# A change to a kernel

A Trainium2 kernel in raw Bass. Each change is traced through the code before it is run; then its result is given, and at the end why.

## The inputs

From the reference program:

~~~python
D_MODEL = 1024
BATCH = 1
SEQ = 256
DEPTH = 2
N_A = DEPTH // 2
N_B = DEPTH - N_A
HEAD_DIM = 64
CHUNK = 128
N_SG = 12
SG_WIDTH = N_SG * HEAD_DIM
DIL_PAIRS = ((128, 1), (512, 4), (2048, 16))
HEADS_PER_DIL = 4
N_DIL_HEADS = HEADS_PER_DIL * len(DIL_PAIRS)
DIL_Q_WIDTH = N_DIL_HEADS * HEAD_DIM
DIL_OUT_WIDTH = HEADS_PER_DIL * HEAD_DIM
N_MEM = 256
MEM_HEADS = 4
MEM_WIDTH = MEM_HEADS * HEAD_DIM
N_EXPERTS = 16
N_EXPERT_GROUPS = 4
EXPERTS_PER_GROUP = N_EXPERTS // N_EXPERT_GROUPS
TOP_K = 2
D_EXPERT = 1024
MOE_BLOCK = 128
ALPHA = (2 * DEPTH) ** 0.25
BETA = (8 * DEPTH) ** -0.25
LN_EPS = 1e-5
ATT_SCALE = 1.0 / math.sqrt(HEAD_DIM)
RET_HEADS = 8
RET_DK = 64
RET_DV = 128
RET_CHUNK = 128
RET_THETA = 10000.0
DSA_HEADS = 8
DSA_DIM = 64
ROT_DIM = DSA_DIM // 4
ROPE_THETA = 500000.0
IDX_HEADS = 4
IDX_DIM = 64
TOPK_MAX = 256
Q_BLOCK = 128
RWKV_HEADS = 8
RWKV_DIM = 64
DECAY_LORA = 64
AAA_LORA = 64
GATE_LORA = 128
RWKV_GN_EPS = 64e-5
D_FF = 2816
RMS_EPS = 1e-6
def setup_inputs(seed=0):
    out = dict(first_inputs(seed))
    for name, value in second_inputs(seed + 1).items():
        if name != "x":
            out[name + "_2"] = value
    return out
def setup_inputs(seed=0):
    import zlib
    import numpy as np
    out = dict(_drawn_inputs(seed))
    spreads = {}
    factors = {'sg_ln_g': 7.659,
     'sg_ln_b': 3.231,
     'norm_ffa_2': 2.7,
     'rwkv_w2_2': 8.0,
     'rwkv_a0_2': 2.848,
     'rwkv_k_k_2': 26.378,
     'rwkv_k_a_2': 5.21,
     'rwkv_ln_w_2': 16.819,
     'rwkv_ln_b_2': 23.986,
     'norm_ffb_2': 4.198,
     'norm_final_2': 22.842}
    for name, (base, spread) in spreads.items():
        noise = np.random.default_rng([zlib.crc32(name.encode()), seed]).standard_normal(out[name].shape)
        drawn = base * np.exp(spread * noise) if base else spread * noise
        out[name] = __import__('jax').numpy.asarray(drawn.astype(out[name].dtype))
    for name, factor in factors.items():
        out[name] = (out[name] * factor).astype(out[name].dtype)
    return out
~~~

## The kernel

This version passes the check below. Parts that the changes do not touch are left out, as marked.

~~~python
from contextlib import ExitStack
import math
import numpy as np
import concourse.bass as bass
from concourse import mybir
F32 = mybir.dt.float32
F32R = mybir.dt.float32r
I32 = mybir.dt.int32
ALU = mybir.AluOpType
ACT = mybir.ActivationFunctionType
AX = mybir.AxisListType
P = 128
D = 1024
KC = D // P
SEQ = 256
T = SEQ // P
LAYERS = 2
# ... lines 18 to 20 left out
DIL_HEADS, DIL_OUT = 12, 4
# ... lines 22 to 24 left out
EXPERTS, GROUPS = 16, 4
CAP = 64
# ... lines 27 to 37 left out
SCALE = 1.0 / math.sqrt(HD)
NEG = -1e30
PAD_LOW = -3e38
MARK = 3e38
# ... lines 42 to 46 left out
BANKS = 4
# ... lines 48 to 77 left out
def constants():
    f = np.float32
    i = np.arange(P)
    s, t = i[:, None], i[None, :]
    one = {}
    one["ident"] = np.eye(P, dtype=f)
# ... lines 84 to 90 stand in the diff
    one["reldist"] = (k - q).astype(f).reshape(P, -1)
    for d in DILATIONS:
        ok = (k <= q) & ((q - k) % d == 0) & ((q - k) // d <= DIL_WINDOW)
        one[f"dil{d}"] = np.where(ok, 0.0, NEG).astype(f).reshape(P, -1)
    two = {}
    two["ident"] = one["ident"]
# ... lines 97 to 113 left out
    dec = np.where(rel >= 0, np.exp(gam[None, :, None] * np.maximum(rel, 0)), 0.0) * HD ** -0.5
    two["decay"] = dec.astype(f).reshape(P, -1)
    two["causal"] = np.where(k <= q, 0.0, NEG).astype(f).reshape(P, -1)
    for name, rot, theta in (("ret", HD, 10000.0), ("rot", ROT, 500000.0)):
        inv = (f(theta) ** (-np.arange(0, rot, 2, dtype=f) / f(rot))).astype(f)
        ang = (np.arange(SEQ, dtype=f)[:, None] * inv[None, :]).astype(f)
# ... lines 120 to 125 stand in the diff
        for name, v in part.items():
            at[name] = (n, n + v.shape[1])
            n += v.shape[1]
            cols.append(np.ascontiguousarray(v, f))
        out.append((at, np.ascontiguousarray(np.concatenate(cols, 1))))
    return out
class Counter:
    def __init__(self, semaphore, step=1, start=0):
        self.semaphore, self.step, self.n, self.base = semaphore, step, start, 0
    def value(self, n):
        v = n * self.step
        return v if isinstance(self.base, int) and self.base == 0 else self.base + v
    def next(self, k=1):
        self.n += k
        return self.value(self.n)
    def peek(self):
        return self.value(self.n + 1)
class Ring:
    def __init__(self, size):
        self.size, self.n, self.rounds = size, 0, 0
    def take(self):
        place, turn = self.n % self.size, self.n // self.size
        self.n += 1
        return place, turn
    def value(self, turn, step=1):
        v = turn * step
        return v if isinstance(self.rounds, int) and self.rounds == 0 else self.rounds * step + v
def build(nc, a, out, regions=("A", "moe0", "B", "moe1", "two"), layers_two=LAYERS):
    (c1_at, _), (c2_at, _) = constants()
    NC = max(max(v[1] for v in c1_at.values()), max(v[1] for v in c2_at.values()))
    with ExitStack() as ctx:
        def sb(name, shape, dt=F32):
            return ctx.enter_context(nc.sbuf_tensor(name, shape, dt))
        def sem(name):
            return ctx.enter_context(nc.semaphore(name))
# ... lines 161 to 166 left out
        X = sb("x_tok", [P, T, D])
        XT, XH = sb_twice("x_chan", [P, KC, SEQ])
        H, H_parts = sb_twice("h_tok", [P, T, D])
        GB = sb("norm_gain_bias", [P, 2, D])
        C = sb("tables", [P, NC + 512])
        ARENA = 21760
        W, W_parts = sb_twice("arena", [P, ARENA])
        ps = ctx.enter_context(nc.psum_tensor("psum", [P, 8, 512], F32))
# ... lines 175 to 192 left out
        def tab(at, name, *shape):
            lo, hi = at[name]
            v = C[:, lo:hi]
            if shape:
                v = v.rearrange("p (a b) -> p a b", b=shape[-1])
            return v
        ident = tab(c1_at, "ident")
        def stage_semaphores(tag, slots):
            return ([sem(f"piece_full{b}{tag}") for b in range(BANKS)],
# ... lines 202 to 208 stand in the diff
        s_full, s_free, s_slot, s_acc_full, s_acc_free, s_used, s_v2p, s_a2p, s_v2a, s_a2v = SEMS["A"]
        def use(semaphores):
            nonlocal s_full, s_free, s_slot, s_acc_full, s_acc_free, s_used, s_v2p, s_a2p, s_v2a, s_a2v
            s_full, s_free, s_slot, s_acc_full, s_acc_free, s_used, s_v2p, s_a2p, s_v2a, s_a2v = semaphores
        s_aj = sem("sum_job_used")
        s_result = sem("result_in_x")
        s_nb = sem("passes_known")
        s_hi, s_split = sem("high_parts"), sem("weights_split")
        s_gates = sem("gates_full")
        s_half = sem("expert_rows_used")
        s_x, s_root_known = sem("tokens_ready"), sem("token_roots")
        s_exp = sem("sparse_exponentials")
# ... lines 221 to 230 stand in the diff
            def __init__(self, eng, name):
                self.e, self.name = eng, name
# ... lines 233 to 293 left out
            def high(self, in_h=False):
# ... lines 295 to 297 left out
                before = self.in_high.get(buf)
                self.in_high[buf] = self.jobs.n
                return buf, before
            def skip(self, k=1):
                self.pieces.n += k
            def take(self):
                return self.pieces.take()[0]
            def filled(self):
                return self.pieces.value((self.pieces.n - 1) // BANKS + 1)
            def emptied(self):
                return self.pieces.value((self.pieces.n - 1) // BANKS + 1)
            def read_out(self, n):
                return self.pieces.value(n // BANKS + 2)
# ... lines 311 to 318 left out
            def mm(self, *args, **kw):
                return nc.tensor.matmul(*args, **kw)
# ... lines 321 to 360 left out
        class Stream(Engine):
            before = None
# ... lines 363 to 376 left out
            def load(self, src, n, width):
                s, r = self.jobs.take()
                self.wait_slot(() if self.before is None else (s,))
                self.e.dma_start(ring[:, s, :n * width].rearrange("p (k n) -> p k n", n=width),
                                 src.rearrange("(k p) n -> p k n", p=P)).then_inc(s_slot[s], 16)
# ... lines 382 to 395 left out
        class Relay(Engine):
            def freed(self, jobs=1, pieces=1):
                for _ in range(pieces):
                    b, r = self.pieces.take()
                self.e.wait_ge(s_full[b], self.pieces.value(r + 1))
                self.jobs.n += jobs
                self.e.sem_inc(s_used, jobs)
            def pad(self):
# ... lines 404 to 406 left out
                if k:
                    b, r = (self.pieces.n - 1) % BANKS, (self.pieces.n - 1) // BANKS
                    self.e.wait_ge(s_full[b], self.pieces.value(r + 1))
                    self.jobs.n += k
                    self.e.sem_inc(s_used, k)
        class Lanes(Engine):
            def other_jobs(self, k):
                self.jobs.n += k
            def sync(self):
                self.e.drain()
            def pad(self, owner=False):
                while self.pieces.n % BANKS:
                    if owner:
                        b = self.take()
                        self.e.wait_ge(s_full[b], self.filled())
                        self.e.nop().then_inc(s_free[b], 1)
                    else:
# ... lines 424 to 436 stand in the diff
            elif len(shape) == 3:
                r = r.rearrange("p (a b c) -> p a b c", b=shape[1], c=shape[2])
            return r
# ... lines 440 to 446 left out
        CAT_L, X_L, MEM_H, MEM_L = (view(lo, KC, SEQ, of=W_parts) for lo in (3584, 5632, 0, 7680))
# ... lines 448 to 453 left out
        XG, PM, PG, PGT = lay(KC, P), lay(T, P), lay(T, P), lay(SEQ)
# ... lines 455 to 469 left out
        LSUM, MX, NMX, RCP = (tiny(DIL_HEADS, T) for _ in range(4))
        ST, MVAR, RSTD = tiny(T, 12, 6)[:, :, 0:4, :], tiny(T, 2), tiny(T)
        EPS, LNEPS, READY = tiny(1), tiny(1), tiny(1)
        SGB = tiny(N_SG)
        NORMS = (("ln1_g", 0), ("ln1_b", 0), ("ln1_g", 1), ("ln1_b", 1), ("ln2_g", 0), ("ln2_b", 0))
        NORM_COLS = tiny(len(NORMS) * KC)
        NORM_ROWS = sb("norm_rows", [len(NORMS) * KC, P])
# ... lines 477 to 485 stand in the diff
        LSE, LW = tiny(DIL_HEADS, T), tiny(DIL_HEADS, T)
        LM, LS4 = tiny(DIL_OUT, T), tiny(DIL_OUT, T)
        NPASS = sb("n_passes", [1, 1], I32)
        ones_t = tab(c1_at, "ones")
# ... lines 490 to 496 left out
        def flat(x):
            return x.rearrange("p a b -> p (a b)")
# ... lines 499 to 502 left out
        pe, v, s, g, sp = (Tensor(nc.tensor, "pe"), Lanes(nc.vector, "v"), Lanes(nc.scalar, "s"),
                           Relay(nc.gpsimd, "g"), Stream(nc.sync, "sp"))
# ... lines 505 to 507 left out
        def copy_channels(en, mine, dst, n_chunks, gain=None, bias=None):
            for i, c in enumerate(range(0, n_chunks, 2)):
# ... lines 510 to 515 left out
                for j in range(m):
                    src, o = ps[:, b, j * SEQ:(j + 1) * SEQ], dst[:, c + j, :]
                    if gain is not None:
# ... lines 519 to 521 left out
                        else:
                            last = nc.scalar.activation(o, src, ACT.Identity, scale=gain[:, c + j:c + j + 1],
                                                        bias=bias[:, c + j:c + j + 1])
                    elif mine:
                        last = nc.vector.tensor_copy(o, src)
# ... lines 527 to 536 stand in the diff
                        pe.e.wait_ge(s_free[b], pe.pieces.value((entry + i) // BANKS + 1))
                    for j in range(2):
                        c = 2 * i + j
                        last = nc.tensor.transpose(ps[:, b, j * SEQ + t * P:j * SEQ + (t + 1) * P],
                                                   src[:, t, c * P:(c + 1) * P], ident)
                    if t == T - 1:
                        last.then_inc(s_full[b], 1)
            return entry
        def chunk_ready(entry, k):
            if k % 2 == 0:
                pe.e.wait_ge(s_free[(entry + k // 2) % BANKS], pe.read_out(entry + k // 2))
        def pe_scores(heads, q, k, first_inc=None):
            for h in heads:
                b = pe.take()
                pe.e.wait_ge(s_free[b], pe.emptied())
# ... lines 552 to 557 left out
        def v_scores(heads, probs, bias=None, settle=True):
# ... lines 559 to 577 left out
            elif settle:
                for n in range(v.pieces.n - len(heads), v.pieces.n):
                    v.e.wait_ge(s_free[(n) % BANKS], v.read_out(n))
        def s_scores(heads, probs, bias=False):
            for h in heads:
                if bias:
# ... lines 584 to 586 left out
                    for t in range(T):
                        last = nc.scalar.activation(probs[:, h, t, :], BUF["scores"][:, i, t, :], ACT.Exp,
                                                    bias=NMX[:, h, t:t + 1], accum_out=LSUM[:, h, t:t + 1])
                    last.then_inc(s_a2v, 1)
                else:
# ... lines 592 to 594 left out
                    for t in range(T):
                        last = nc.scalar.activation(probs[:, h, t, :], ps[:, b, t * SEQ:(t + 1) * SEQ], ACT.Exp,
                                                    bias=NMX[:, h, t:t + 1], scale=SCALE,
# ... lines 598 to 606 left out
        def pe_values(heads, probs, val, out_head, first, final, bank0=4):
# ... lines 608 to 613 left out
            def values(h, i, n):
# ... lines 615 to 638 left out
        def v_norm(buf, n, eps, gain=None, bias=None):
# ... lines 640 to 677 left out
        def v_gain_and_bias(loads):
            v.e.wait_ge(s_load["gb"], 16 * loads)
            v.sync()
            for t in range(T):
                nc.vector.tensor_tensor(X[:, t, :], X[:, t, :], GB[:, 0, :], ALU.mult)
            v.sync()
            for t in range(T):
                nc.vector.tensor_tensor(X[:, t, :], X[:, t, :], GB[:, 1, :], ALU.add)
        def s_load_gb(gain, bias, n, wait=True):
# ... lines 687 to 737 left out
        def v_add_experts(l, between=None):
# ... lines 739 to 763 left out
        def pe_a():
# ... lines 765 to 767 left out
            mem, x = (MEM_H, MEM_L), (XH, X_L)
# ... lines 769 to 775 left out
            for i in range(2 * SG // BLK):
# ... lines 777 to 785 left out
                if i == 2:
                    pe.transposes([(j * P, SGW[:, 8 + j, :], P, P) for j in range(4)])
                    pe.e.wait_ge(s_load["norms"], 16 * len(NORMS))
# ... lines 789 to 792 left out
            pe.e.wait_ge(s_v2p, pe.c["v2p"].next())
            for i in range(3):
                b = pe.take()
                pe.e.wait_ge(s_free[b], pe.emptied())
# ... lines 797 to 801 left out
            pe.e.wait_ge(s_free[(q_piece) % BANKS], pe.read_out(q_piece))
# ... lines 803 to 805 left out
            pe.e.wait_ge(s_v2p, pe.c["v2p"].next())
            pe.to_channels(UG, 6)
            for n in range(3):
                pe.e.wait_ge(s_free[(pe.pieces.n - 1 - n) % BANKS], pe.read_out(pe.pieces.n - 1 - n))
            pe.e.wait_ge(s_acc_free, pe.c["accf"].peek())
# ... lines 811 to 813 left out
            for n in (pe.pieces.n - 2, pe.pieces.n - 1):
                pe.e.wait_ge(s_free[n % BANKS], pe.read_out(n))
        def s_a():
            s.e.dma_start(C[:, 0:P], a["tables1"][:, 0:P]).then_inc(s_load["ident"], 16)
            s.e.dma_start(H[:, :, :], a["mem"].rearrange("(t p) n -> p t n", p=P)).then_inc(s_load["mem"], 16)
            s.e.dma_start(X[:, :, :], a["x"].rearrange("(t p) n -> p t n", p=P)).then_inc(s_load["x"], 16)
# ... lines 820 to 842 left out
            s_part_high()
            s.skip(3)
# ... lines 845 to 850 stand in the diff
            s_root_table()
            s_part_high()
            s.skip(5)
        def v_a():
# ... lines 855 to 867 left out
            v.e.wait_ge(s_load["tables1"], 16)
# ... lines 869 to 887 left out
            v.e.wait_ge(s_load["gb"], 32)
# ... lines 889 to 908 left out
            nc.vector.nop().then_inc(s_v2p, 1)
# ... lines 910 to 914 left out
            nc.vector.tensor_tensor(CAT_L[:, 6:8, :], mem_out, f32(CAT_H[:, 6:8, :]), ALU.subtract).then_inc(s_acc_free, 1)
# ... lines 916 to 936 left out
        def sp_a():
            sp.blocks(a["w_mem_k"][0], 0, MEM_W)
            sp.e.wait_ge(s_load["mem"], 16)
            sp.blocks(a["w_mem_v"][0], 0, MEM_W)
            sp.blocks(a["w_in_a"], 0, (RAW - 2) * BLK)
            sp.e.dma_start(C[:, P:a["tables1"].shape[1]], a["tables1"][:, P:]).then_inc(s_load["tables1"], 16)
# ... lines 943 to 949 stand in the diff
            sp.blocks(a["w_in_a"], (RAW - 2) * BLK, 2 * SG + MEM_W)
            sp.blocks(a["w_mem_k"][1], 0, MEM_W)
            sp.blocks(a["w_mem_v"][1], 0, MEM_W)
            sp.blocks(a["w_out_a"], 0, D)
        slopes = [float(2.0 ** (-8.0 * (h + 1) / DIL_HEADS)) for h in range(DIL_HEADS)]
        v_block_at = {1: 1, 2: 2}
        PTR4 = view(9728, 4, T, SEQ)
        def pe_score_pair(p, q, k):
            banks = []
            for _ in range(2):
                banks.append(pe.take())
                pe.e.wait_ge(s_free[banks[-1]], pe.emptied())
# ... lines 962 to 972 left out
        def pe_value_pair(p, turned, out, val, probs):
            for n in turned:
                pe.e.wait_ge(s_free[n % BANKS], pe.read_out(n))
# ... lines 976 to 979 left out
        def pe_b():
            pe.stage("B")
            entry = pe_turn_tokens(X)
# ... lines 983 to 988 left out
            pe.e.wait_ge(s_free[q_piece % BANKS], pe.read_out(q_piece))
# ... lines 990 to 995 left out
            for n in k_pieces:
                pe.e.wait_ge(s_free[n % BANKS], pe.read_out(n))
            def score(p):
                pe_score_pair(p, lambda h: QT[rows_of(h), h // 2, :], lambda h: KT[rows_of(h), h // 2, :])
            def values(p, turned):
                if p % 2 == 0:
                    done = v_pieces[p // 2]
                    pe.e.wait_ge(s_free[done % BANKS], pe.read_out(done))
# ... lines 1004 to 1055 left out
        def s_b():
# ... lines 1057 to 1060 left out
            gain, bias = norm_col("ln2_g", 0), norm_col("ln2_b", 0)
            for c in range(0, KC, 2):
                b = s.take()
                s.e.wait_ge(s_full[b], s.filled())
                for j in range(2):
                    last = nc.scalar.activation(XH[:, c + j, :], ps[:, b, j * SEQ:(j + 1) * SEQ], ACT.Identity,
                                                scale=gain[:, c + j:c + j + 1], bias=bias[:, c + j:c + j + 1])
# ... lines 1068 to 1125 left out
        def v_b():
# ... lines 1127 to 1130 left out
            gain, bias = norm_col("ln2_g", 0), norm_col("ln2_b", 0)
# ... lines 1132 to 1235 left out
            nc.vector.tensor_tensor(flat(B_CAT_L[:, 0:2, :]), DIL_RATES[:, 0, :], flat(f32(CAT_H[:, 0:2, :])),
                                    ALU.subtract).then_inc(s_acc_free, 1)
# ... lines 1238 to 1241 left out
            nc.vector.tensor_tensor(flat(B_CAT_L[:, 2:4, :]), ps[:, 7, :], flat(f32(CAT_H[:, 2:4, :])),
                                    ALU.subtract).then_inc(s_acc_free, 1)
# ... lines 1244 to 1282 left out
            return {2: (None if l == 0 else 5, 4), 3: (2, 3)}.get(j, (None, None))
        def spare_loaded(l, i):
# ... lines 1285 to 1316 stand in the diff
                opened = [pe.take() for _ in range(2)]
                for b in opened:
                    pe.e.wait_ge(s_free[b], pe.emptied())
                return opened
            def step(j, opened, act, spares=(None, None)):
                rows = []
                for spare in spares:
# ... lines 1324 to 1327 left out
                    else:
                        pe.e.wait_ge(s_spare[spare], spare_loaded(l, spare))
# ... lines 1330 to 1341 left out
            def half_step(half, opened):
                rows = []
# ... lines 1344 to 1352 left out
            def gather(i):
                b = pe.take()
                pe.e.wait_ge(s_free[b], pe.emptied())
# ... lines 1356 to 1361 left out
            def read(piece):
                pe.e.wait_ge(s_free[piece % BANKS], pe.read_out(piece))
# ... lines 1364 to 1377 left out
            def down(last=False, first=False):
                up_piece = pe.pieces.n - 2
                pe.e.wait_ge(s_v2p, pe.c["v2p"].next())
# ... lines 1381 to 1414 left out
                for half in range(2):
                    read(down_piece + half)
# ... lines 1417 to 1422 stand in the diff
            def body(i):
                for _ in range(2):
# ... lines 1425 to 1427 left out
        def s_moe(l):
            s.stage(f"moe{l}")
            s_stds()
            copy_channels(s, 0, XT, KC, norm_col("ln1_g", l), norm_col("ln1_b", l))
            s.e.wait_ge(s_v2a, s.c["v2a"].next())
            nc.scalar.activation(flat(PR), flat(LG), ACT.Exp).then_inc(s_a2v, 1)
            if l == 0:
                s_load_rows()
            s.skip(2)
            def evict(dst):
                b = s.take()
                s.e.wait_ge(s_full[b], s.filled())
                nc.scalar.activation(dst, ps[:, b, 0:dst.shape[1]], ACT.Copy).then_inc(s_free[b], 1)
            def pair(last):
# ... lines 1442 to 1451 left out
                for t in range(T):
                    evict(PGT[:, t * P:(t + 1) * P])
                evict(YD[:, 0:512])
                if last:
# ... lines 1456 to 1462 stand in the diff
            s_load_gb(a["ln2_g"][l], a["ln2_b"][l], D, wait=False)
            def body(i):
# ... lines 1465 to 1468 left out
        def v_moe(l):
# ... lines 1470 to 1473 left out
            v_root_of(1)
            v_hat(1)
# ... lines 1476 to 1485 stand in the diff
            v.sync()
            def over_experts(x):
                return x.unsqueeze(2).broadcast_to([P, T, EXPERTS])
            nc.vector.tensor_tensor(LG[:, :, :], logits, over_experts(MX[:, 0, :]), ALU.subtract).then_inc(s_v2a, 1)
            v.sync()
            nc.vector.nop().then_inc(s_free[b], 1)
            v.e.wait_ge(s_a2v, v.c["a2v"].next())
            nc.vector.tensor_reduce(LSUM[:, 0, :], PR[:, :, :], AX.X, ALU.add)
# ... lines 1494 to 1503 stand in the diff
            nc.vector.tensor_tensor(TOP2[:, :, :], of[:, :, 0:2], of[:, :, 2:4], ALU.max)
            nc.vector.tensor_tensor(LOW2[:, :, :], of[:, :, 0:2], of[:, :, 2:4], ALU.min)
# ... lines 1506 to 1509 left out
            nc.vector.tensor_tensor(BEST[:, :], BEST[:, :], LOW2[:, :, 0], ALU.max)
            v.sync()
# ... lines 1512 to 1558 stand in the diff
                cols = bass.ds(pr * 2, 2)
                nc.vector.tensor_copy(POS2[:, :, :], PSEL[:, :, cols])
                nc.vector.tensor_copy(GT2[:, :, :], GATES[:, :, cols])
                v.sync()
                nc.vector.tensor_scalar(PSEL[:, :, cols], POS2[:, :, :], -float(CAP), None, ALU.add)
                for t in range(T):
                    for e in range(2):
                        last = nc.vector.tensor_scalar(PM[:, t, e * CAP:(e + 1) * CAP], iota, POS2[:, t, e:e + 1],
                                                       None, ALU.is_equal)
                return last
# ... lines 1569 to 1574 left out
            def evict(dst):
                b = v.take()
                v.e.wait_ge(s_full[b], v.filled())
                nc.vector.tensor_copy(dst, ps[:, b, :]).then_inc(s_free[b], 1)
            def pair(i, last):
# ... lines 1580 to 1582 left out
                else:
                    gates_in_places()
                    v.sync()
                    places(later_pair(v, i + 1)).then_inc(s_v2p, 1)
                v.skip(2)
                for half in range(2):
# ... lines 1589 to 1591 left out
                    v.e.wait_ge(s_free[gate % BANKS], v.read_out(gate))
# ... lines 1593 to 1595 left out
                evict(flat(HT[:, 4:8, :]))
                if not last:
                    evict(flat(XG[:, 4:8, :]))
                v.skip(T + 1)
                if last:
# ... lines 1601 to 1607 stand in the diff
            nc.vector.tensor_reduce(CNT[:, 4:5], CNT[:, 1:SEQ // CAP], AX.X, ALU.add)
# ... lines 1609 to 1615 stand in the diff
                    pair(i * 2 + (1 + k), False)
            loops(v, l, later_pairs(v), body)
            pair(PAIRS - 1, True)
        def g_moe(l):
            g.stage(f"moe{l}")
            g.skip(6 + 2)
            def steps_done(n, ring_jobs=2):
                for _ in range(n):
                    g.e.wait_ge(s_half, g.c["half"].next())
                    g.jobs.n += ring_jobs
                    if ring_jobs:
# ... lines 1627 to 1652 left out
        def sp_moe(l):
            sp.stage(f"moe{l}")
            used, old = sp.before
            def rows_of_expert(w, e, j, pr):
                src = a[w][l, bass.ds(pr * 2 + e, 1), j * 2 * P:(j + 1) * 2 * P, :]
                sp.e.lower_val(src.offset * 4)
                return src.rearrange("o (p k) n -> p (o k) n", p=P)
            def one(w, e, j, pr):
                sl, r = sp.jobs.take()
                src = rows_of_expert(w, e, j, pr)
                sp.wait_slot()
                sp.e.dma_start(EXPERT_ROWS[sl], src).then_inc(s_slot[sl], 16)
# ... lines 1665 to 1673 left out
            def spare(i, w, e, j):
                sp.e.dma_start(spare_rows(l)[i], rows_of_expert(w, e, j, 0)).then_inc(s_spare[i], 16)
            def spare_half(i, half, w, e, j):
                src = rows_of_expert(w, e, j, 0)[:, :, half * 512:(half + 1) * 512]
                sp.e.dma_start(spare_rows(l)[i][half], src).then_inc(s_spare[i], 16)
# ... lines 1679 to 1693 left out
            if l == 1:
                sp.e.wait_ge(SEMS["B"][3], 2)
# ... lines 1696 to 1700 left out
            spare(0, "w_gate", 0, 3)
            spare(1, "w_gate", 1, 3)
            if l == 0:
# ... lines 1704 to 1717 stand in the diff
                sp.enter(f"moe{l}", (i, 1))
                for k in range(2):
# ... lines 1720 to 1723 left out
            for half in range(2):
                for e in range(2 * PAIRS - 2, 2 * PAIRS):
                    sl, r = sp.jobs.take()
                    src = a["w_down"][l, e, 3 * 2 * P:4 * 2 * P, half * 512:(half + 1) * 512]
                    sp.wait_slot()
                    sp.e.dma_start(COLUMN_ROWS[sl], src.rearrange("(p k) n -> p k n", p=P)).then_inc(s_slot[sl], 16)
# ... lines 1730 to 1755 left out
        IS, RL, WORKD, MASK = lay(T, SEQ), lay(T, SEQ), lay(T, SEQ), lay(T, SEQ)
# ... lines 1757 to 1784 left out
        def v_rms(between=None):
# ... lines 1786 to 1792 left out
        def s_rate(t):
# ... lines 1794 to 1796 left out
            nc.scalar.activation(RSTD[:, t:t + 1], SS[:, t:t + 1], ACT.Sqrt, bias=EPS[:, :],
                                 scale=1.0 / D).then_inc(s_root_known, 1)
# ... lines 1799 to 1803 left out
        def s_part_high(in_h=False):
            sl = s.job()
            buf, before = s.high(in_h)
# ... lines 1807 to 1833 left out
        def pe_tok(act, entry=None, first_inc=None, late=None):
# ... lines 1835 to 1856 left out
        def pe_chan(act, entry=None):
# ... lines 1858 to 1867 left out
        def s_high(dst, gain, n_chunks=KC, first=0):
            for c in range(first, n_chunks, 2):
                b = s.take()
                s.e.wait_ge(s_full[b], s.filled())
                for j in range(2):
                    last = nc.scalar.activation(dst[:, c + j, :], ps[:, b, j * SEQ:(j + 1) * SEQ], ACT.Copy,
                                                scale=1.0 if gain is None else gain[:, c + j:c + j + 1])
                last.then_inc(s_a2v, 1)
        def v_low(dst, high, gain, n_chunks=KC, first=0):
# ... lines 1877 to 1890 left out
        def pe_ffn():
            entry = pe_turn_tokens(X, s_x)
# ... lines 1893 to 1945 left out
        def s_ffn(gain, ahead=None):
# ... lines 1947 to 1968 left out
        def v_ffn(gain, ahead=None):
# ... lines 1970 to 2444 left out
        def pe_headsum(src, n_chunks=4):
# ... lines 2446 to 3123 left out
    (_, tables1), (_, tables2) = constants()
# ... lines 3125 to 3142 left out
~~~

## The check

Each version is built for the chip and then run in the instruction-level simulator with its race detector on. The run must end, and the outputs must be finite and agree with the reference within bounds. A version can fail by a data race, a semaphore race, a deadlock, NaN or inf, wrong values, a read of memory that it has not written, or a refusal by the build. The simulator fills memory that was never written with NaN and refuses most reads of bytes that still belong to an earlier tile.

## Change 1, to the kernel above

~~~diff
--- before.py
+++ after.py
@@ -84,7 +84,7 @@
     one["before"] = (s < t).astype(f)
     one["ones"] = np.ones((P, P), f)
     one["zeros"] = np.zeros((P, P), f)
-    one["iota"] = np.broadcast_to(np.arange(CAP, dtype=f), (P, CAP))
+    one["iota"] = np.broadcast_to(np.arange(CAP, dtype=f) + 1, (P, CAP))
     one["causal_qp"] = (s <= t).astype(f)
     q = (i[:, None, None] + P * np.arange(T)[None, :, None])
     k = np.arange(SEQ)[None, None, :]
@@ -120,6 +120,8 @@
         for fn, g in (("cos", np.cos), ("sin", np.sin)):
             v = g(ang.astype(np.float64)).astype(f).reshape(T, P, rot // 2).transpose(1, 0, 2)
             two[f"{name}_{fn}"] = v.reshape(P, -1)
+    row, col = i[:, None], np.arange(EXPERTS)[None, :]
+    one["group_sum"] = np.where(row < 96, row % 32 == col, row - 112 == col).astype(f)
     out = []
     for part in (one, two):
         at, n, cols = {}, 0, []
@@ -202,7 +204,8 @@
                     [sem(f"piece_free{b}{tag}") for b in range(BANKS)],
                     [sem(f"slot_loaded{s}{tag}") for s in range(slots)],
                     sem("acc_full" + tag), sem("acc_free" + tag), sem("slots_used" + tag),
-                    sem("vector_to_tensor" + tag), sem("scalar_to_tensor" + tag),
+                    sem("vector_to_tensor" + tag),
+                    sem(("expert_counts" if "moe" in tag else "scalar_to_tensor") + tag),
                     sem("vector_to_scalar" + tag), sem("scalar_to_vector" + tag))
         RING_OF = {"A": RAW, "moe0": EXPERT_SLOTS, "B": RAW, "moe1": EXPERT_SLOTS, "two": RAW}
         SEMS = {r: stage_semaphores("_" + r, slots) for r, slots in RING_OF.items()}
@@ -221,10 +224,11 @@
         s_factors = sem("dilated_factors_known")
         s_room = sem("arena_free_for_experts")
         s_routed = sem("channels_read_by_router")
+        s_counts = {l: SEMS[f"moe{l}"][7] for l in range(LAYERS)}
         s_gained = sem("gain_and_bias_read")
         s_spare = [sem(f"spare_rows_loaded{i}") for i in range(SPARES)]
         s_load = {n: sem(f"loaded_{n}") for n in
-                  ("norms", "x", "mem", "tables1", "tables2", "ident", "sgw", "router", "brouter", "gb", "rows", "lora", "w0")}
+                  ("norms", "x", "mem", "tables1", "tables2", "ident", "sgw", "router", "route_bias_cols", "gb", "rows", "lora", "w0")}
         s_out = sem("stored")
         block = ctx.enter_context(nc.Block())
         class Engine:
@@ -424,13 +428,13 @@
                         self.skip()
                 while self.jobs.n % self.jobs.size:
                     self.jobs.n += 1
-        small = sb("small", [P, 1152])
+        small = sb("small", [P, 1200])
         tiny_at = [0]
         def tiny(*shape):
             size = int(np.prod(shape))
             lo = tiny_at[0]
             tiny_at[0] += size
-            assert tiny_at[0] <= 1152
+            assert tiny_at[0] <= 1200
             r = small[:, lo:lo + size]
             if len(shape) == 2:
                 r = r.rearrange("p (a b) -> p a b", b=shape[1])
@@ -477,9 +481,12 @@
         TOP2, LOW2, BEST = tiny(T * GROUPS, 2), tiny(T * GROUPS, 2), tiny(T * GROUPS)
         SGBR = sb("sg_bias_rows", [N_SG, P])
         WR = sb("router_weights", [P, KC, EXPERTS])
+        WR_FLAT = WR.rearrange("p k n -> p (k n)")
+        LOGIT_PARTS = sb("logit_parts", [P, SEQ])
         BR = tiny(EXPERTS)
         LG, PR, SEL, E01, GATES, POS, PSEL = (tiny(T, EXPERTS) for _ in range(7))
-        GSUM, PAIR = tiny(T, 12), tiny(T, 4)
+        GSUM, PAIR, TOP_GROUP = tiny(T, 12), tiny(T, 4), tiny(T, 8)
+        GATHER_COLS = tiny(LAYERS * 2, KC)
         WORK, WORK2, TOP = tiny(T, 24), tiny(T, 24), tiny(T, 8)
         CNT = tiny(8)
         POS2, GT2 = tiny(T, 2), tiny(T, 2)
@@ -527,10 +534,12 @@
                     else:
                         last = nc.scalar.activation(o, src, ACT.Copy)
                 last.then_inc(s_free[b], 1)
-        def pe_turn_tokens(src=H, ready=None):
+        def pe_turn_tokens(src=H, ready=None, between=None):
             entry = pe.pieces.n
             banks = [pe.take() for _ in range(KC // 2)]
             for t in range(T):
+                if t and between is not None:
+                    between()
                 pe.e.wait_ge(ready or s_v2p, pe.c["x" if ready else "v2p"].next())
                 for i, b in enumerate(banks):
                     if t == 0:
@@ -845,6 +854,10 @@
             s_scores(MH, PRB)
             copy_piece(s, MV[1])
             s_values(MH)
+            for i in range(LAYERS):
+                for j, x in enumerate((a["ln1_g"], a["ln1_b"])):
+                    s.e.dma_start(GATHER_COLS[:, 2 * i + j, :].rearrange("p (j k) -> p j k", k=2),
+                                  x[i].rearrange("(j q k) -> q j k", q=P, k=2)).then_inc(s_load["route_bias_cols"], 16)
             s_load_gb(a["ln1_g"][0], a["ln1_b"][0], D)
             s_high(CAT_H, None, 6)
             s_part_high()
@@ -943,7 +956,7 @@
             sp.e.dma_start(SGW[:, :, :], a["sg_w"].rearrange("g p q -> p g q")).then_inc(s_load["sgw"], 16)
             sp.e.dma_start(SGBR[:, :], a["sg_b"]).then_inc(s_load["sgw"], 16)
             sp.e.dma_start(WR[:, :, :], a["w_router"].rearrange("(k p) n -> p k n", p=P)).then_inc(s_load["router"], 16)
-            sp.e.dma_start(BR[:, :], a["b_router"].partition_broadcast(P)).then_inc(s_load["brouter"], 16)
+            sp.e.dma_start(BR[:, :], a["b_router"].partition_broadcast(P)).then_inc(s_load["route_bias_cols"], 16)
             for i, (name, l) in enumerate(NORMS):
                 sp.e.dma_start(NORM_ROWS[i * KC:(i + 1) * KC, :], a[name][l:l + 1, :].rearrange("o (c p) -> (o c) p", p=P))\
                     .then_inc(s_load["norms"], 16)
@@ -1285,32 +1298,45 @@
             return {4: (32, 48)[l], 5: 16}.get(i, 16 * (l + 1))
         def pe_moe(l):
             pe.stage(f"moe{l}")
-            entry = pe_turn_tokens(X)
             pe.e.wait_ge(s_load["router"], 16)
             pe.e.wait_ge(s_load["tables1"], 16)
+            pe.e.wait_ge(s_acc_free, pe.c["accf"].next())
+            accumulators = [4, 5, 6, 7]
+            def clear(n):
+                for _ in range(n):
+                    pe.mm(ps[:, accumulators.pop(0), :], tab(c1_at, "zeros"), C[:, 0:512], start=True, stop=True)
+            def keep_busy(n):
+                b = pe.pieces.n % BANKS
+                pe.e.wait_ge(s_free[b], pe.pieces.value(pe.pieces.n // BANKS + 1))
+                for _ in range(n):
+                    pe.mm(ps[:, b, :], ident, C[:, 0:512], start=True, stop=True)
+            clear((1, 3)[l])
+            entry = pe_turn_tokens(X, between=lambda: clear((2, 1)[l]))
+            clear(len(accumulators))
             b = pe.take()
             pe.e.wait_ge(s_free[b], pe.emptied())
-            for t in range(T):
-                for k in range(KC):
-                    if t == 0:
-                        chunk_ready(entry, k)
-                    last = pe.mm(ps[:, b, t * EXPERTS:(t + 1) * EXPERTS], XT[:, k, t * P:(t + 1) * P], WR[:, k, :],
-                                 start=(k == 0), stop=(k == KC - 1))
+            for k in range(KC):
+                group = k % 4
+                cols = EXPERTS * (k - 1 if group == 3 else k)
+                chunk_ready(entry, k)
+                last = pe.mm(ps[32 * group:32 * group + 32, b, 256:512], WR_FLAT[:, cols:cols + 32], XT[:, k, :],
+                             start=(k < 4), stop=(k >= 4))
+            last.then_inc(s_routed, 1)
+            pe.e.wait_ge(s_v2p, pe.c["v2p"].next())
+            for t in range(T):
+                last = pe.mm(ps[:, b, t * EXPERTS:(t + 1) * EXPERTS], LOGIT_PARTS[:, t * P:(t + 1) * P],
+                             tab(c1_at, "group_sum"), start=True, stop=True)
             last.then_inc(s_full[b], 1)
-            pe.e.wait_ge(s_acc_free, pe.c["accf"].next())
-            zeros = tab(c1_at, "zeros")
-            for i in range(4):
-                last = pe.mm(ps[:, 4 + i, :], zeros, flat(XT[:, 0:2, :]), start=True, stop=True)
-            last.then_inc(s_routed, 1)
+            keep_busy(7)
             pe.e.wait_ge(s_v2p, pe.c["v2p"].next())
             b = pe.take()
             pe.e.wait_ge(s_free[b], pe.emptied())
             before = tab(c1_at, "before")
             pe.mm(ps[:, b, 0:16], before, E01[:, 0, :], start=True, stop=True)
             pe.mm(ps[:, b, 16:32], ones_t, E01[:, 0, :], start=True, stop=False)
-            pe.mm(ps[:, b, 16:32], before, E01[:, 1, :], start=False, stop=True)
+            pe.mm(ps[:, b, 16:32], before, E01[:, 1, :], start=False, stop=True).then_inc(s_full[b], 1)
             pe.mm(ps[:, b, 32:48], ones_t, E01[:, 0, :], start=True, stop=False)
-            pe.mm(ps[:, b, 32:48], ones_t, E01[:, 1, :], start=False, stop=True).then_inc(s_full[b], 1)
+            pe.mm(ps[:, b, 32:48], ones_t, E01[:, 1, :], start=False, stop=True).then_inc(s_counts[l], 1)
             def pair_rows(x, k):
                 return x.rearrange("p (j q k) -> p j k q", q=P, k=2)[:, k // 2, k % 2, :]
             def two_pieces():
@@ -1417,6 +1443,7 @@
                     for t in range(T):
                         scatter(t, half)
                 return gate
+            keep_busy(2)
             pe.e.wait_ge(s_v2p, pe.c["v2p"].next())
             rest(begin([gather(0), gather(1)]), True)
             rest(down(first=True))
@@ -1456,7 +1483,14 @@
                     evict(YD[:, 512:1024])
                 else:
                     s.skip()
-            evict(flat(XG[:, 0:4, :]))
+            b = s.take()
+            s.e.wait_ge(s_load["route_bias_cols"], 16 + 16 * 2 * LAYERS)
+            s.e.wait_ge(s_full[b], s.filled())
+            for k in range(4):
+                gain, bias = (GATHER_COLS[:, 2 * l + x, k:k + 1] for x in range(2))
+                last = nc.scalar.activation(XG[:, k, :], ps[:, b, k * P:(k + 1) * P], ACT.Identity,
+                                            scale=gain, bias=bias)
+            last.then_inc(s_free[b], 1)
             s.skip()
             pair(False)
             s.e.wait_ge(s_full[(s.pieces.n - 1) % BANKS], s.filled())
@@ -1476,10 +1510,11 @@
             copy_channels(v, 1, XT, KC, norm_col("ln1_g", l), norm_col("ln1_b", l))
             nc.vector.memset(GSUM[:, :, :], PAD_LOW)
             nc.vector.memset(WORK2[:, :, :], PAD_LOW)
-            v_gain_and_bias(4 + 4 * l)
-            v.sync()
-            nc.vector.nop().then_inc(s_gained, 1)
+            nc.vector.memset(TOP_GROUP[:, :, :], PAD_LOW)
+            v.sync()
             b = v.take()
+            v.e.wait_ge(s_routed, l + 1)
+            nc.vector.tensor_copy(LOGIT_PARTS[:, :], ps[:, b, 256:512]).then_inc(s_v2p, 1)
             v.e.wait_ge(s_full[b], v.filled())
             logits = ps[:, b, 0:T * EXPERTS].rearrange("p (t n) -> p t n", t=T)
             nc.vector.tensor_reduce(MX[:, 0, :], logits, AX.X, ALU.max)
@@ -1494,10 +1529,9 @@
             v.sync()
             nc.vector.reciprocal(RCP[:, 0, :], LSUM[:, 0, :])
             v.sync()
-            nc.vector.tensor_tensor(PR[:, :, :], PR[:, :, :], over_experts(RCP[:, 0, :]), ALU.mult)
-            v.sync()
-            v.e.wait_ge(s_load["brouter"], 16)
-            nc.vector.tensor_tensor(SEL[:, :, :], PR[:, :, :], BR.unsqueeze(1).broadcast_to([P, T, EXPERTS]), ALU.add)
+            v.e.wait_ge(s_load["route_bias_cols"], 16 + 16 * 2 * LAYERS)
+            for t in range(T):
+                nc.vector.scalar_tensor_tensor(SEL[:, t, :], PR[:, t, :], RCP[:, 0, t:t + 1], BR[:, :], ALU.mult, ALU.add)
             v.sync()
             of = SEL.rearrange("p t (g j) -> p (t g) j", g=GROUPS)
             gs = GSUM[:, :, 0:GROUPS]
@@ -1512,47 +1546,35 @@
             nc.vector.tensor_tensor(gs, BEST.rearrange("p (t g) -> p t g", t=T),
                                     LOW2[:, :, 1].rearrange("p (t g) -> p t g", t=T), ALU.max)
             v.sync()
-            def mark_best(values, n, best, out):
-                for t in range(T):
-                    nc.vector.max(TOP[:, t, :], values[:, t, :])
-                v.sync()
-                nc.vector.memset(TOP[:, :, best:8], PAD_LOW)
-                v.sync()
-                for t in range(T):
-                    nc.vector.match_replace(WORK[:, t, 0:n + 8], TOP[:, t, :], values[:, t, :], MARK)
-                v.sync()
-                return nc.vector.tensor_scalar(out, WORK[:, :, 0:n], MARK, None, ALU.is_equal)
-            mark_best(GSUM, GROUPS, 1, PAIR[:, :, :])
+            nc.vector.tensor_reduce(TOP_GROUP[:, :, 0], gs, AX.X, ALU.max)
+            v.sync()
+            for t in range(T):
+                nc.vector.match_replace(WORK[:, t, 0:GROUPS + 8], TOP_GROUP[:, t, :], GSUM[:, t, :], MARK)
+            v.sync()
+            nc.vector.tensor_scalar(PAIR[:, :, :], WORK[:, :, 0:GROUPS], MARK, -2 * NEG, ALU.is_equal, ALU.mult)
             v.sync()
             w2 = WORK2[:, :, 0:EXPERTS].rearrange("p t (g j) -> p t g j", g=GROUPS)
             sel = SEL.rearrange("p t (g j) -> p t g j", g=GROUPS)
-            in_best = PAIR.unsqueeze(3).broadcast_to([P, T, GROUPS, EXPERTS // GROUPS])
-            for t in range(T):
-                nc.vector.tensor_tensor(w2[:, t], sel[:, t], in_best[:, t], ALU.mult)
-            v.sync()
-            nc.vector.tensor_scalar(PAIR[:, :, :], PAIR[:, :, :], -NEG, NEG, ALU.mult, ALU.add)
-            v.sync()
-            for t in range(T):
-                nc.vector.tensor_tensor(w2[:, t], w2[:, t], in_best[:, t], ALU.add)
-            v.sync()
-            mark_best(WORK2, EXPERTS, 2, E01[:, :, :]).then_inc(s_v2p, 1)
+            room = PAIR.unsqueeze(3).broadcast_to([P, T, GROUPS, EXPERTS // GROUPS])
+            for t in range(T):
+                nc.vector.scalar_tensor_tensor(w2[:, t], room[:, t], NEG, sel[:, t], ALU.add, ALU.min)
+            v.sync()
+            for t in range(T):
+                nc.vector.max(TOP[:, t, :], WORK2[:, t, :])
+            v.sync()
+            nc.vector.memset(TOP[:, :, 2:8], PAD_LOW)
+            v.sync()
+            for t in range(T):
+                nc.vector.match_replace(WORK[:, t, :], TOP[:, t, :], WORK2[:, t, :], MARK)
+            v.sync()
+            nc.vector.tensor_scalar(E01[:, :, :], WORK[:, :, 0:EXPERTS], MARK, None, ALU.is_equal).then_inc(s_v2p, 1)
+            nc.vector.tensor_tensor(PR[:, :, :], PR[:, :, :], over_experts(RCP[:, 0, :]), ALU.mult)
             v.sync()
             nc.vector.tensor_tensor(GATES[:, :, :], PR[:, :, :], E01[:, :, :], ALU.mult)
-            nc.vector.tensor_scalar(POS[:, :, :], E01[:, :, :], 1e4, -1e4, ALU.mult, ALU.add)
-            v.sync()
-            nc.vector.tensor_reduce(LSUM[:, 0, :], GATES[:, :, :], AX.X, ALU.add)
-            v.sync()
-            nc.vector.reciprocal(RCP[:, 0, :], LSUM[:, 0, :])
-            v.sync()
-            for t in range(T):
-                nc.vector.tensor_scalar(GATES[:, t, :], GATES[:, t, :], RCP[:, 0, t:t + 1], None, ALU.mult)
             b = v.take()
             v.e.wait_ge(s_full[b], v.filled())
-            nc.vector.tensor_tensor(PSEL[:, :, :], ps[:, b, 0:32].rearrange("p (t n) -> p t n", t=T),
-                                    E01[:, :, :], ALU.mult)
-            nc.vector.tensor_reduce(CNT[:, 0:1], ps[:, b, 32:48], AX.X, ALU.max).then_inc(s_free[b], 1)
-            v.sync()
-            nc.vector.tensor_tensor(PSEL[:, :, :], PSEL[:, :, :], POS[:, :, :], ALU.add)
+            nc.vector.scalar_tensor_tensor(PSEL[:, :, :], ps[:, b, 0:32].rearrange("p (t n) -> p t n", t=T), 1.0,
+                                           E01[:, :, :], ALU.add, ALU.mult)
             v.sync()
             iota = tab(c1_at, "iota")
             def places(pr):
@@ -1601,7 +1623,23 @@
                     v.skip()
                 else:
                     evict(YD[:, 512:1024])
-            places(0).then_inc(s_v2p, 1)
+            for t in range(T):
+                for x in range(2):
+                    last = nc.vector.tensor_scalar(PM[:, t, x * CAP:(x + 1) * CAP], iota, PSEL[:, t, x:x + 1],
+                                                   None, ALU.is_equal)
+            last.then_inc(s_v2p, 1)
+            nc.vector.tensor_reduce(LSUM[:, 0, :], GATES[:, :, :], AX.X, ALU.add)
+            nc.vector.tensor_copy(POS2[:, :, :], PSEL[:, :, 0:2])
+            v.sync()
+            nc.vector.reciprocal(RCP[:, 0, :], LSUM[:, 0, :])
+            nc.vector.tensor_scalar(PSEL[:, :, 0:2], POS2[:, :, :], -float(CAP), None, ALU.add)
+            v.sync()
+            for t in range(T):
+                nc.vector.tensor_scalar(GATES[:, t, :], GATES[:, t, :], RCP[:, 0, t:t + 1], None, ALU.mult)
+            v.e.wait_ge(s_counts[l], 1)
+            nc.vector.tensor_reduce(CNT[:, 0:1], ps[:, b, 32:48], AX.X, ALU.max).then_inc(s_free[b], 1)
+            v.sync()
+            nc.vector.tensor_copy(GT2[:, :, :], GATES[:, :, 0:2])
             for m in range(1, SEQ // CAP):
                 nc.vector.tensor_scalar(CNT[:, m:m + 1], CNT[:, 0:1], float(m * CAP), None, ALU.is_gt)
             v.sync()
@@ -1609,7 +1647,17 @@
             v.sync()
             nc.vector.tensor_copy(NPASS[0:1, 0:1], CNT[0:1, 4:5]).then_inc(s_nb, 1)
             v.skip()
-            evict(flat(XG[:, 4:8, :]))
+            b = v.take()
+            v.e.wait_ge(s_load["route_bias_cols"], 16 + 16 * 2 * LAYERS)
+            v.e.wait_ge(s_full[b], v.filled())
+            for k in range(4):
+                gain, bias = (GATHER_COLS[:, 2 * l + x, 4 + k:5 + k] for x in range(2))
+                last = nc.vector.tensor_scalar(XG[:, 4 + k, :], ps[:, b, k * P:(k + 1) * P], gain, bias,
+                                               ALU.mult, ALU.add)
+            last.then_inc(s_free[b], 1)
+            v_gain_and_bias(4 + 4 * l)
+            v.sync()
+            nc.vector.nop().then_inc(s_gained, 1)
             pair(0, False)
             def body(i):
                 for k in range(2):
@@ -1704,14 +1752,15 @@
                 spare_half(4, 1, "w_down", 1, 2)
             for sl in range(SLOTS + 4, EXPERT_SLOTS - 1):
                 first_turn(sl)
-            sp.e.wait_ge(s_gained, l + 1)
-            spare(3, "w_down", 1, 3)
             sp.e.wait_ge(s_routed, l + 1)
             first_turn(EXPERT_SLOTS - 1)
             for j in (1, 2):
                 for e, i in enumerate(down_spares(l, j)):
                     if i is None:
                         one("w_down", e, j, 0)
+                if j == 1:
+                    sp.e.wait_ge(s_gained, l + 1)
+                    spare(3, "w_down", 1, 3)
             gate_and_up(1)
             steps = later_pairs(sp)
             with sp.e.Fori(0, steps) as i:
~~~

### Trace

1. The hunks in order.
 - `iota` becomes 1..64. A table `group_sum` [128,16] joins tables1.
 - Semaphore 7 of each moe stage is renamed and aliased as `s_counts[l]`. `brouter` becomes `route_bias_cols`.
 - `small` grows 1152 to 1200 words. New: `LOGIT_PARTS` [128,256], `TOP_GROUP`, `GATHER_COLS`, `WR_FLAT`.
 - `pe_turn_tokens` gains `between`.
 - `s_a` adds four column DMAs. `sp_a` renames the `BR` semaphore.
 - `pe_moe`: accumulator clears move, the router runs in four column tiles, and `keep_busy` and an earlier `s_full` are added.
 - `s_moe` and `v_moe`: gain and bias go on gathered rows. Top-k, positions, gates and counts are reordered, and `v_gain_and_bias` moves after the gather.
 - `sp_moe`: the `s_gained` wait and `spare(3)` move later.

2. Space. `TOP_GROUP` is 2*8=16 words and `GATHER_COLS` 4*8=32, so 48 in all: 1152+48=1200, and the assert holds. SBUF grows by 192+1024+64 bytes per partition at most. The full total cannot be formed.

3. Router algebra. For k=0,1,2 `cols` is 0,16,32, so rows 32g..32g+15 hold chunk k. For k=3 `cols`=32, so rows 96..111 meet chunk 2 and rows 112..127 meet chunk 3. k=7 takes 96:128, which stays inside the 128 columns. `group_sum` picks `row % 32 == col` below 96 and `row - 112 == col` above, which is exactly the useful rows. The other rows are finite and multiplied by zero.

4. Can the four starts clear one another? Output partitions start at 0, 32, 64, 96, each of 32. The Trainium skill's PSUM page gives the cleared region as bank times quadrants written. `start=(k < 4)` fires once per quadrant and k=4..7 accumulate there. No clearing crosses quadrants.

5. Partial sums to SBUF. The k=7 matmul increments `s_routed`, V waits `l + 1`, copies 256:512, and increments `s_v2p`. PE waits for it before writing 0:32 of the same bank. TensorE matmuls complete in program order, so k=7 covers the earlier ones. V next waits on `s_full[b]`. These accesses do not overlap.

6. `s_v2p` count on PE: tokens 1 and 2, parts 3, `E01` 4, `PM` 5. The printed V increments after the tokens are parts, `E01`, `PM`, in that order. The token increments lie in unprinted lines that are unchanged.

7. Pieces. Transposes are 0..3, logits 4 (bank 0), ranks 5 (bank 1), gathers 6 and 7. `keep_busy(7)` targets bank 1 with `5 // 4 + 1` = 2, the value that `emptied()` demands after the take. `keep_busy(2)` targets bank 2 with 6//4+1=2. Those banks' transposes have been evicted by then. S skips 4 and 5, takes 6 and skips 7; V takes 4 and 5, skips 6 and takes 7.

8. Clears. `accumulators` pops 1+2+1 for l=0 and 3+1+0 for l=1, four each. The moving operand `C[:, 0:512]` is `ident`, `before`, `ones`, `zeros`, 4*128 finite columns, after the `tables1` wait. The single `s_acc_free` wait now precedes the token waits. Its producer is left out; a wait that used to cover four banks still precedes all four clears.

9. Is the early `s_full` on piece 5 safe? PE increments after the second matmul into 16:32, then writes 32:48 of bank 1. V wakes and reads `ps[:, b, 0:32]`. The bytes are disjoint, and the two 0:32 groups are finished, so clearing bits cannot alter them. The count read of 32:48 has `v.e.wait_ge(s_counts[l], 1)`, and the free follows it. Yet nothing keeps V's read apart in time from PE's last two writes. The skill's PSUM page says that such an overlap in one bank and quadrant raises `PSUM_COLLISION`, at disjoint columns too. As a byte race this closes; as a bank conflict it stays open, depending on timing and on whether the simulator checks banks.

10. Group choice. `PAIR` is 2e30 or 0; adding -1e30 gives 1e30 or -1e30; `min` with `sel` keeps the group or gives -1e30. `TOP_GROUP` slots 1..7 hold `PAD_LOW` and match only `GSUM` columns 4..11, which hold the same. `TOP` slots 2..7 likewise match padding columns 16..23. Each dependent pair has a `v.sync()`.

11. Selection scores and gates. `SEL` = PR*RCP+BR, and `PR` is multiplied by the same `RCP` later, before `reciprocal` overwrites it. `GATES` then follows after a sync. Its sum, reciprocal and scaling are separated by syncs, and `GT2` is copied after another. All new Vector operands start at partition 0, and in each instruction at most one input comes from PSUM.

12. Positions. Chosen entries hold rank+1 and match `iota` 1..64. Unchosen ones hold 0, later -64, and never match. `POS2` is copied before `PSEL` is lowered, with a sync between.

13. Bias columns. Increments are 16 from SP plus 4*16 from ACT, 80 in total; every wait is `16 + 16 * 2 * LAYERS` = 80. No partial set can satisfy it. The layout `(j q k) -> q j k` equals `pair_rows` with column 2j+k, so k=5 is j=2, k%2=1 on both sides. Empty places become the bias instead of 0; finite rows meet zero weights in the scatter.

14. Can `v_gain_and_bias` change `X` under the gather? V first waits for `s_full` of piece 7, issued after piece 6, so both gathers have finished. Later pairs need the `PM` that `pair` writes after the gain and its drain; they see the gained `X`, and their evictions stay plain.

15. `GB` reuse: ACT reloads it after `pair(False)` and a full wait on a later piece; its down projection depends on V's later `s_v2p`. That orders it behind the gain.

16. SP: could `s_gained` deadlock behind `one("w_down", e, 1, 0)`? Those slots free through gate and up work already loaded. V reaches `s_gained` after gathers that need no ring slot, and `spare(3)` serves only j=3. `first_turn(EXPERT_SLOTS - 1)` keeps its `s_routed` wait, now placed after the last `XT` read. Its exact bytes are left out.

17. Weighing. Arithmetic, counts and byte orders close. The riskiest access is V's read of 0:32 beside PE's writes to 32:48 in bank 1; the disjoint columns close it for bytes, not for the bank. A bank-aware detector would report it, which makes B the main alternative. A pass is the likelier forecast.

Verdict before the run: it passes the check (chance of passing: 66 in 100).

### Result

The version failed with a data race.

~~~text
PsumBankConflict: PSUM bank conflict (core 0): DVE READ(psum) and the earlier PE WRITE(psum) both use PSUM bank 1, partitions 0-31, and nothing orders them: the earlier instruction is PE instruction #864 and engine DVE is only synchronized with PE instructions through #862.
Prior Instruction I-1023 :  PE Matmult out=[dt.float32@psum_set+544:[[4096, 128], [1, 16]]] in=[dt.float32@small_set+477:[[1200, 128], [1, 16]], dt.float32@tables_set+256:[[4832, 128], [1, 128]]] start_tensor_calc=False stop_tensor_calc=True tile_size=(128, 128) tile_position=(0, 0)  update:S[expert_counts_moe0]++1
Current Instruction I-16653 : DVE TensorScalarPtr wait:S[piece_full1_moe0]>=2 out=[dt.float32@small_set+557:[[1200, 128], [1, 32]]] in=[dt.float32@psum_set+512:[[4096, 128], [1, 32]], 1, dt.float32@small_set+461:[[1200, 128], [1, 32]]] op0=AluOpType.add reverse0=False op1=AluOpType.mult reverse1=False apply_transpose=False is_tensor_scalar_addr=False is_scalar_tensor_tensor=True is_tensor_tensor_scan=False negate_second_output=False 
~~~

## Trying a fix

Step 9 found this conflict. V, released by `piece_full1_moe0` after PE instruction #862, reads `ps[:, b, 0:32]` (psum_set+512) while PE #864 writes 32:48 (+544) of bank 1; `expert_counts_moe0` guards only the later count read, not the bank.

~~~diff
--- before.py
+++ after.py
@@ -1336,6 +1336,7 @@
             pe.mm(ps[:, b, 16:32], ones_t, E01[:, 0, :], start=True, stop=False)
             pe.mm(ps[:, b, 16:32], before, E01[:, 1, :], start=False, stop=True).then_inc(s_full[b], 1)
-            pe.mm(ps[:, b, 32:48], ones_t, E01[:, 0, :], start=True, stop=False)
-            pe.mm(ps[:, b, 32:48], ones_t, E01[:, 1, :], start=False, stop=True).then_inc(s_counts[l], 1)
+            counts_bank = (b - 1) % BANKS
+            pe.mm(ps[:, counts_bank, 32:48], ones_t, E01[:, 0, :], start=True, stop=False)
+            pe.mm(ps[:, counts_bank, 32:48], ones_t, E01[:, 1, :], start=False, stop=True).then_inc(s_counts[l], 1)
             def pair_rows(x, k):
                 return x.rearrange("p (j q k) -> p j k q", q=P, k=2)[:, k // 2, k % 2, :]
@@ -1524,5 +1525,4 @@
             nc.vector.tensor_tensor(LG[:, :, :], logits, over_experts(MX[:, 0, :]), ALU.subtract).then_inc(s_v2a, 1)
             v.sync()
-            nc.vector.nop().then_inc(s_free[b], 1)
             v.e.wait_ge(s_a2v, v.c["a2v"].next())
             nc.vector.tensor_reduce(LSUM[:, 0, :], PR[:, :, :], AX.X, ALU.add)
@@ -1575,5 +1575,5 @@
             v.e.wait_ge(s_full[b], v.filled())
             nc.vector.scalar_tensor_tensor(PSEL[:, :, :], ps[:, b, 0:32].rearrange("p (t n) -> p t n", t=T), 1.0,
-                                           E01[:, :, :], ALU.add, ALU.mult)
+                                           E01[:, :, :], ALU.add, ALU.mult).then_inc(s_free[b], 1)
             v.sync()
             iota = tab(c1_at, "iota")
@@ -1638,5 +1638,6 @@
                 nc.vector.tensor_scalar(GATES[:, t, :], GATES[:, t, :], RCP[:, 0, t:t + 1], None, ALU.mult)
             v.e.wait_ge(s_counts[l], 1)
-            nc.vector.tensor_reduce(CNT[:, 0:1], ps[:, b, 32:48], AX.X, ALU.max).then_inc(s_free[b], 1)
+            counts_bank = (b - 1) % BANKS
+            nc.vector.tensor_reduce(CNT[:, 0:1], ps[:, counts_bank, 32:48], AX.X, ALU.max).then_inc(s_free[counts_bank], 1)
             v.sync()
             nc.vector.tensor_copy(GT2[:, :, :], GATES[:, :, 0:2])
~~~

The counts move to bank 0, whose logits V has read and drained before the `E01` signal. Its free now follows the count read, so piece 8 cannot overwrite the counts; bank 1 is freed by the position read. Each bank keeps one increment and the early `s_full` stays. The count read needs only `s_counts`, so no wait cycle appears. The main risk is a second fault in left-out lines, such as an accumulator or arena overlap hidden so far. Chance of passing: 77 in 100.

The patched version passed the check.

The run confirms that counts in bank 0 close the conflict; the patched version was not run on a chip. The patch cures the fault and keeps the early `s_full`. It gives up the early release of bank 0: piece 8 now waits until V has read the counts, while bank 1 is released sooner. Dropping the `nop` release and adding the one on the position read were not tested separately.

## Why change 1 failed

The deciding rule is the Trainium skill's PSUM page: guard PSUM by bank and quadrant, not by address. Before the change, `s_full` stood on the last matmul into `32:48`, so V's one wait covered every PE write to that bank.

A chip is exposed too: the page says a collision at disjoint columns raises `PSUM_COLLISION`, and that colliding readers mostly get wrong data. Whether the short matmuls really coincide with the read depends on timing; not run.

The trace in hindsight. Step 9 found the exact pair and the missing order, then wrote "As a byte race this closes; as a bank conflict it stays open, depending on timing and on whether the simulator checks banks". The weighing went wrong there: a detector of missing order needs no actual coincidence in time, and the check lists a data race as a failure. Step 17 granted that the access closes "for bytes, not for the bank", and still called a pass likelier.

The printed order was enough to make the finding certain on every schedule, so it should have led. The recounts in steps 2, 7, 8 and 13 hold. The patched version passed with them unchanged, and no second fault showed.

To carry over. When a change raises a PSUM bank's full semaphore before the last TensorE write into that bank, check that every ScalarE or VectorE read or write behind it is ordered with the remaining TensorE writes by bank and quadrant, even if the columns are disjoint.
